# A change to a kernel

A Trainium2 kernel in Tile. Each change is traced through the code before it is run; then its result is given, and at the end why.

## The inputs

From the reference program:

~~~python
D_MODEL = 2048
BATCH = 1
SEQ = 256
DEPTH = 1
MIX_WIDTH = D_MODEL
SSM_WIDTH = MIX_WIDTH // 2
SSM_GROUP = 16
SSM_GROUPS = SSM_WIDTH // SSM_GROUP
SSM_STATE = 64
DT_MIN = 1e-3
DT_MAX = 1e-1
QK_NOPE_DIM = 128
QK_ROPE_DIM = 64
V_HEAD_DIM = 128
MLA_WIDTH = MIX_WIDTH - SSM_WIDTH
MLA_HEADS = MLA_WIDTH // V_HEAD_DIM
Q_LORA_RANK = D_MODEL // 4
KV_LORA_RANK = D_MODEL // 8
ROPE_THETA = 10000.0
Q_BLOCK = 128
IN_WIDTH = SSM_WIDTH + Q_LORA_RANK + KV_LORA_RANK + QK_ROPE_DIM
D_FF = ((8 * D_MODEL // 3 + 255) // 256) * 256
CONV_WIDTH = 3
RMS_EPS = 1e-6
kernel_name = 'hybrid_s5_mla_convffn_layer'
_first_inputs = setup_inputs
_narrow_inputs = setup_inputs
~~~

The reference program's inputs, by name, type and shape:

~~~text
x: float32 [1, 256, 2048]
positions: int32 [1, 256]
attn_norm_w: float32 [1, 2048]
w_in: float32 [1, 2048, 1856]
ssm_lambda_re: float32 [1, 64, 64]
ssm_lambda_im: float32 [1, 64, 64]
ssm_log_dt: float32 [1, 64]
ssm_b_re: float32 [1, 64, 64, 16]
ssm_b_im: float32 [1, 64, 64, 16]
ssm_c_re: float32 [1, 64, 16, 64]
ssm_c_im: float32 [1, 64, 16, 64]
ssm_d: float32 [1, 1024]
ssm_w_glu: float32 [1, 1024, 1024]
ssm_b_glu: float32 [1, 1024]
mla_q_norm_w: float32 [1, 512]
mla_w_uq: float32 [1, 512, 1536]
mla_kv_norm_w: float32 [1, 256]
mla_w_ukv: float32 [1, 256, 2048]
ssm_out_norm_w: float32 [1, 1024]
mla_out_norm_w: float32 [1, 1024]
w_out: float32 [1, 2048, 2048]
ffn_norm_w: float32 [1, 2048]
ffn_w_up: float32 [1, 2048, 11264]
ffn_conv_w: float32 [1, 3, 11264]
ffn_conv_b: float32 [1, 11264]
ffn_w_down: float32 [1, 5632, 2048]
final_norm_w: float32 [2048]
~~~

## The kernel

This version passes the check below. Parts that the changes do not touch are left out, as marked.

~~~python
import math
from contextlib import ExitStack
import numpy as np
import concourse.bass as bass
import concourse.tile as tile
from concourse import mybir
from concourse._compat import with_exitstack
from concourse.masks import make_identity
F32 = mybir.dt.float32
F32R = mybir.dt.float32r
I32 = mybir.dt.int32
AF = mybir.ActivationFunctionType
ALU = mybir.AluOpType
AX = mybir.AxisListType
PSUM = bass.MemoryType.PSUM
P = 128
STEPS = "12131330233300" + "110101101011" + "0101101010" + "111" + "1101101101101100"
T = 256
D = 2048
NPAIR = 32
EPS = 1e-6
SCALE = 192.0 ** -0.5
MAGIC = 12582912.0
# ... lines 24 to 27 left out
PIC = 3.1415925
HALF = 0.4999999
BF16 = mybir.dt.bfloat16
NEG = -(2.0 ** 126)
_PACK = [
# ... lines 33 to 38 left out
OFF = {}
# ... lines 40 to 43 left out
NPACK = _o
@with_exitstack
def layer_kernel(ctx: ExitStack, tc: tile.TileContext, pack, pos, xt, bk, w_in, w_kpe, w_uqn,
                 w_uqp, w_kn, w_v, w_glu, w_out, w_up, w_down, final_w, out):
    nc = tc.nc
    V, A, G_, PE, SP = nc.vector, nc.scalar, nc.gpsimd, nc.tensor, nc.sync
    const = ctx.enter_context(tc.tile_pool(name="const", bufs=1))
    wp = ctx.enter_context(tc.tile_pool(name="wp", bufs=3))
    r0 = ctx.enter_context(tc.tile_pool(name="r0", bufs=1, side="right"))
    psm = ctx.enter_context(tc.tile_pool(name="psm", bufs=3, space=PSUM))
    psw = ctx.enter_context(tc.tile_pool(name="psw", bufs=5, space=PSUM))
    def mm_bank():
        return psm.tile([P, 512], F32, tag="mm", name="mm")
    def wk_bank():
        return psw.tile([P, 512], F32, tag="wk", name="wk")
    def up_order(i):
        return ((0, 0), (1, 0), (0, 1), (1, 1)) if i == 0 else ((0, 0), (0, 1), (1, 0), (1, 1))
    SH, ROOM = 16, 64
    def placed(pool, shape, dtype, tag, name, sh):
        n = math.prod(shape[1:])
        t = pool.tile([P, n + ROOM], dtype, tag=tag, name=name)[:, sh:sh + n]
        if len(shape) == 2:
            return t
        names = "abc"[:len(shape) - 1]
        return t.rearrange(f"p ({' '.join(names)}) -> p {' '.join(names)}",
                           **{c: m for c, m in zip(names, shape[1:])})
    chunks = []
    u_order = [(ct, hf) for hf in range(2) for ct in range(5)] + [(ct, hf) for ct in range(5, 8) for hf in range(2)]
    KPE_AT = 8
    for i, (ct, hf) in enumerate(u_order):
        chunks.append(w_in[ct, hf])
        if i == KPE_AT:
            chunks.append(w_kpe)
    for ct in range(8, 14):
        for hf in range(2):
            chunks.append(w_in[ct, hf])
    heads_w = {"k": w_kn, "v": w_v, "qn": w_uqn, "qp": w_uqp}
    head_order = (("qn", 0), ("qn", 1), ("qp", 0), ("k", 0), ("qn", 2), ("k", 1), ("qp", 1), ("v", 0), ("qn", 3),
                  ("v", 1))
    for n, i in head_order:
        chunks.append(heads_w[n][i])
    turned = set()
    def out_chunks(half):
        for g in range(4):
            for k in range(0, 8, 2):
                turned.add(len(chunks))
                chunks.append(w_out[4 * g:4 * g + 4, half, :, 128 * k:128 * k + 256].rearrange("c p n -> p c n"))
    out_chunks(1)
    for i in range(8):
        chunks.append(w_glu[i])
    out_chunks(0)
    first_up = len(chunks)
    for i in range(44):
        for gv, hf in up_order(i):
            chunks.append(w_up[i, gv, hf])
    last_down = len(chunks) + 66
    for g in range(4):
        for i in range(22):
            chunks.append(w_down[g, i])
    raws, splits = {}, {}
    state = {"dma": 0, "prep": 0, "use": 0}
    more, extra = [], []
    PREP_AHEAD = 2
    def w_dma_to(n):
        while state["dma"] < min(n, len(chunks)):
            i = state["dma"]
            src = chunks[i]
            pool = more[0] if more and i % 5 in (1, 3) else wp
            raw = pool.tile([P, 1024], F32, tag="raw", name="raw")
            dst = raw.rearrange("p (c n) -> p c n", c=4) if i in turned else raw
            state["last"] = SP.dma_start(dst, src).ins
            raws[i] = raw
            state["dma"] += 1
    def urgent():
        return tc.high_priority(offset=200)
    def load_after(dst, src):
        with tc.issue_after(state["last"]):
            SP.dma_start(dst, src)
    def w_prep_to(n):
        while state["prep"] < min(n, len(chunks)):
            i = state["prep"]
            w_dma_to(i + 1)
            raw = raws.pop(i)
            if i == KPE_AT + 1:
                wt = wp.tile([P, 1024], F32, tag="hi", name="wt")
                V.tensor_tensor(out=wt.rearrange("p (k n) -> p k n", n=64),
                                in0=raw.rearrange("p (k n) -> p k n", n=64),
                                in1=prm("attn_w").unsqueeze(2).to_broadcast([P, 16, 64]), op=ALU.mult)
                splits[i] = (wt, None)
            else:
                if i >= last_down and (i - last_down) % 6 >= 3:
                    hi, lo = extra[(i - last_down) % 6 - 3]
                else:
                    hi = wp.tile([P, 1024], F32R, tag="hi", name="hi")
                    lo = placed(wp, [P, 1024], F32R, "lo", "lo", SH if first_up <= i < last_down - 66 else 0)
                h_, l_, r_ = hi, lo, raw
                if i in turned:
                    h_, l_ = (t.rearrange("p (k c n) -> p c k n", k=2, c=4) for t in (hi, lo))
                    r_ = raw.rearrange("p (c k n) -> p c k n", k=2, c=4)
                A.copy(h_, r_)
                V.tensor_tensor(out=l_, in0=r_, in1=h_.bitcast(F32), op=ALU.subtract)
                splits[i] = (hi, lo)
            state["prep"] += 1
            w_dma_to(i + 1 + (5 if more else 3))
    def w_next():
        i = state["use"]
        w_prep_to(i + 1 + PREP_AHEAD)
        state["use"] += 1
        return splits.pop(i)
    def mm3(ps, wh, wl, xh, xl, nk, first, last):
        for k in range(nk):
            PE.matmul(ps, wh(k), xh(k), start=(first and k == 0), stop=False)
            PE.matmul(ps, wh(k), xl(k), start=False, stop=False)
        for k in range(nk):
            PE.matmul(ps, wl(k), xh(k), start=False, stop=(last and k == nk - 1))
    def mm_wide(ps, wh, wl, xp, nk, first, last):
        n = ps.shape[-1] // 2
        for k in range(nk):
            PE.matmul(ps, wh(k), xp(k), start=(first and k == 0), stop=False)
        for k in range(nk):
            PE.matmul(ps[:, n:], wl(k), xp(k)[:, 0], start=False, stop=(last and k == nk - 1))
    def col(t, k, n=128):
        return t[:, k * n:(k + 1) * n]
    pk = const.tile([P, NPACK], F32, name="pk")
    NA0, NA1 = OFF["attn_w"][1], OFF["q_norm"][0]
    def prm(name, a=0, n=None):
        o, c = OFF[name]
        return pk[:, o + a:o + (c if n is None else a + n)]
    def quads(dtype, name):
        ts = [placed(r0, [P, 4, T], dtype, f"xh{i}", f"{name}{i}", 0) for i in range(4)]
        return lambda k: ts[k // 4][:, k % 4, :]
    xh = quads(F32R, "xh")
    xl = placed(r0, [P, 16, T], F32R, "xl", "xl", 0)
    xr = placed(r0, [P, 16, T], F32, "rA", "xr", 0)
    left1 = ExitStack()
    mid = left1.enter_context(tc.tile_pool(name="mid", bufs=1))
    cpool = left1.enter_context(tc.tile_pool(name="cpool", bufs=1))
    ssm_stack = ExitStack()
    sp = ssm_stack.enter_context(tc.tile_pool(name="sp", bufs=1))
    cA = cpool.tile([P, 2048], F32, tag="cA", name="cA")
    A.dma_start(pk[:, 0:NA0], pack[:, 0:NA0])
    spare = mid.tile([P, 2, 1024], F32R, tag="mB", name="spare")
    lead = []
    for c in range(3):
        raw = cA[:, 1024 * c:1024 * c + 1024] if c < 2 else mid.tile([P, 1024], F32, tag="mC", name="raw2")
        hl = (spare[:, 0], spare[:, 1]) if c == 0 else (wp.tile([P, 1024], F32R, tag="hi", name="hi"),
                                                        placed(wp, [P, 1024], F32R, "lo", "lo", 0))
        lead.append((raw, *hl))
    for k in range(0, 8, 2):
        SP.dma_start(xr[:, k:k + 2], xt[:, k:k + 2, :])
# ... lines 194 to 201 left out
    posi = const.tile([P, T], I32, tag="row", bufs=2, name="posi")
    epad = sp.tile([P, 8, 2, 2, 2, 16], F32, name="epad")
    clps = [sp.tile([P, 2, 4, 4, 2, 16], F32, name=f"clp{i}") for i in range(3)]
    mt = [sp.tile([P, 4, 4, 32], F32, name=f"mt{i}") for i in range(2)]
    spv = [sp.tile([P, 2, 4, 64], F32, name=f"spv{i}") for i in range(2)]
    ones = const.tile([P, P], F32, name="ones")
    V.memset(ones, 1.0)
    warm = const.tile([P, 1], F32, name="warm")
    A.activation(warm, ones[:, 0:1], AF.Square)
    wps = wk_bank()
    for _ in range(10):
        PE.matmul(wps[:, 0:128], ones, ones, start=True, stop=True)
    ident = const.tile([P, P], F32, name="ident")
    make_identity(nc, ident)
    eps_t = const.tile([P, 1], F32, name="eps_t")
    G_.memset(eps_t, EPS)
    eps4_t = const.tile([P, 1], F32, name="eps4_t")
    G_.memset(eps4_t, 4.0 * EPS)
    hpi = const.tile([P, 1], F32, name="hpi")
    G_.memset(hpi, math.pi / 2.0)
    mask = const.tile([P, P], BF16, name="mask")
    G_.memset(mask, 0.0)
    G_.affine_select(out=mask, in_=mask, pattern=[[-1, P]], compare_op=ALU.is_ge, fill=NEG,
                     base=0, channel_multiplier=1)
    identb = const.tile([P, P], BF16, name="identb")
    G_.tensor_copy(identb, ident)
    for t in [epad] + clps + mt + spv:
        G_.memset(t, 0.0)
    def flip(dst, src):
        for d, s in zip(dst, src):
            PE.transpose(d, s, ident)
    def tok_sums(parts, ps=None):
        ps = wk_bank() if ps is None else ps
        for h in range(2):
            for i, a in enumerate(parts):
                PE.matmul(ps[:, h:h + 1], a[:, 128 * h:128 * h + 128], ones[:, 0:1], start=(i == 0),
                          stop=(i == len(parts) - 1))
        return ps[:, 0:2]
    def tok_rsqrt(ps, n, eps=None):
        r = const.tile([P, 2], F32, tag="rtok", bufs=6, name="rtok")
        A.activation(r, ps, AF.Sqrt, bias=eps_t if eps is None else eps, scale=1.0 / n)
        V.reciprocal(out=r, in_=r)
        return r
    def tok_rows(r):
        ps = wk_bank()
        for h in range(2):
            PE.matmul(ps[:, 128 * h:128 * h + 128], r[:, h:h + 1].to_broadcast([P, P]), ident,
                      start=True, stop=True)
        return ps[:, :T]
    def split_scaled(hi, lo, src, w):
        A.activation(hi, src, AF.Copy, scale=w)
        V.scalar_tensor_tensor(out=lo, in0=src, scalar=w, in1=hi.bitcast(F32), op0=ALU.mult, op1=ALU.subtract)
    def x_prep(k0, n):
        for k in range(k0, k0 + n):
            split_scaled(xh(k), xl[:, k, :], xr[:, k, :], prm("attn_w", k, 1))
    xss = const.tile([P, 2, 4], F32, name="xss")
    def x_squares(g):
        for h in range(2):
            ps = wk_bank()
            flip([ps[:, 128 * c:128 * c + 128] for c in range(4)],
                 [xr[:, 4 * g + c, 128 * h:128 * h + 128] for c in range(4)])
            sq = sp.tile([P, 512], F32, tag="tv", bufs=2, name="sq")
            A.activation(sq, ps, AF.Square, accum_out=xss[:, h, g:g + 1])
    rx = const.tile([P, T], F32, name="rx")
    def wrap(dst, src, k):
        V.tensor_scalar(out=k, in0=src, scalar1=INV2PI, scalar2=MAGIC, op0=ALU.mult, op1=ALU.add)
        V.tensor_scalar(out=k, in0=k, scalar1=-MAGIC, scalar2=None, op0=ALU.add)
        yield
        V.scalar_tensor_tensor(out=dst, in0=k, scalar=-C1, in1=src, op0=ALU.mult, op1=ALU.add)
        V.scalar_tensor_tensor(out=dst, in0=k, scalar=-C2, in1=dst, op0=ALU.mult, op1=ALU.add)
        yield
        V.scalar_tensor_tensor(out=dst, in0=k, scalar=-C3, in1=dst, op0=ALU.mult, op1=ALU.add)
        V.tensor_scalar(out=dst, in0=dst, scalar1=PIC, scalar2=-PIC, op0=ALU.min, op1=ALU.max)
        yield
    NA = 288
    NW = NA + T
    cosT = const.tile([P, T], F32, name="cosT")
    sinT = const.tile([P, T], F32, name="sinT")
    pp = sp.tile([P, 2, 2, 128], F32, name="pp")
    wkk = sp.tile([P, 2, 2, 128], F32, name="wkk")
    r4 = sp.tile([P, 32], F32, name="r4")
    trn, trh, trl = (sp.tile([P, 32], F32, name=n) for n in ("trn", "trh", "trl"))
    iof = sp.tile([P, 64], F32, name="iof")
    def ssm_setup():
        big1 = mid.tile([P, 2048], F32, tag="mC", name="big1")
        big2 = placed(cpool, [P, 3072], F32, "cx", "big2", 0)
        used = [0, 0]
        def small(n):
            i = 0 if n > 500 and used[0] + n <= 2048 else 1
            t = (big1, big2)[i][:, used[i]:used[i] + n]
            used[i] += n
            assert used[1] <= 3072
            return t
        ang, angr, sn, cn = (small(NW) for _ in range(4))
        dt, lrdt, th, thr = (small(160) for _ in range(4))
        mag = small(NA)
        A.activation(dt, prm("log_dt"), AF.Exp)
        V.tensor_copy(ang[:, NA:], posi)
        V.tensor_scalar(out=ang[:, NA:], in0=ang[:, NA:], scalar1=prm("invf"), scalar2=None, op0=ALU.mult)
        V.tensor_tensor(out=lrdt, in0=prm("lam_re"), in1=dt, op=ALU.mult)
        V.tensor_tensor(out=th, in0=prm("lam_im"), in1=dt, op=ALU.mult)
        yield
        yield from wrap(thr, th, small(160))
        V.tensor_tensor(out=ang[:, 0:160].rearrange("p (l q) -> p l q", l=5),
                        in0=thr[:, 0:32].unsqueeze(1).to_broadcast([P, 5, 32]),
                        in1=prm("lpow").unsqueeze(2).to_broadcast([P, 5, 32]), op=ALU.mult)
        V.tensor_scalar(out=ang[:, 160:288], in0=thr[:, 32:160], scalar1=prm("kpow"), scalar2=None, op0=ALU.mult)
        for l in range(5):
            A.activation(mag[:, 32 * l:32 * l + 32], lrdt[:, 0:32], AF.Exp, scale=float(l))
        A.activation(mag[:, 160:288], lrdt[:, 32:160], AF.Exp, scale=prm("kpow"))
        yield
        yield from wrap(angr, ang, small(NW))
        phi = angr[:, 128:160]
        V.tensor_scalar(out=trn, in0=phi, scalar1=INV2PI, scalar2=None, op0=ALU.mult)
# ... lines 316 to 331 left out
        yield
        kr, ki = ar[:, 160:288], ai[:, 160:288]
        A.copy(wkk[:, 0, 0], kr)
        A.copy(wkk[:, 0, 1], ki)
        A.activation(wkk[:, 1, 0], ki, AF.Copy, scale=-1.0)
        A.copy(wkk[:, 1, 1], kr)
        lr, li = prm("lam_re", 0, 32), prm("lam_im", 0, 32)
        nr, den, t1, zr, zi = (small(32) for _ in range(5))
        ni = ai[:, 32:64]
        V.tensor_scalar(out=nr, in0=ar[:, 32:64], scalar1=-1.0, scalar2=None, op0=ALU.add)
        V.tensor_tensor(out=den, in0=lr, in1=lr, op=ALU.mult)
        V.tensor_tensor(out=t1, in0=li, in1=li, op=ALU.mult)
        V.tensor_tensor(out=den, in0=den, in1=t1, op=ALU.add)
        V.reciprocal(out=den, in_=den)
        yield
        V.tensor_tensor(out=zr, in0=nr, in1=lr, op=ALU.mult)
        V.tensor_tensor(out=t1, in0=ni, in1=li, op=ALU.mult)
        V.tensor_tensor(out=zr, in0=zr, in1=t1, op=ALU.add)
        V.tensor_tensor(out=zr, in0=zr, in1=den, op=ALU.mult)
        V.tensor_tensor(out=zi, in0=ni, in1=lr, op=ALU.mult)
        V.tensor_tensor(out=t1, in0=nr, in1=li, op=ALU.mult)
        V.tensor_tensor(out=zi, in0=zi, in1=t1, op=ALU.subtract)
        V.tensor_tensor(out=zi, in0=zi, in1=den, op=ALU.mult)
        yield
        pt = small(128).rearrange("p (q l) -> p q l", l=4)
        arv = ar[:, 0:128].rearrange("p (l q) -> p q l", l=4)
        aiv = ai[:, 0:128].rearrange("p (l q) -> p q l", l=4)
        zrb = zr.unsqueeze(2).to_broadcast([P, 32, 4])
        zib = zi.unsqueeze(2).to_broadcast([P, 32, 4])
        def pv(s, c):
            return pp[:, s, c].rearrange("p (q l) -> p q l", l=4)
        V.tensor_tensor(out=pv(0, 0), in0=arv, in1=zrb, op=ALU.mult)
        V.tensor_tensor(out=pt, in0=aiv, in1=zib, op=ALU.mult)
        V.tensor_tensor(out=pv(0, 0), in0=pv(0, 0), in1=pt, op=ALU.subtract)
        V.tensor_tensor(out=pv(0, 1), in0=arv, in1=zib, op=ALU.mult)
        yield
        V.tensor_tensor(out=pt, in0=aiv, in1=zrb, op=ALU.mult)
        V.scalar_tensor_tensor(out=pv(0, 1), in0=pv(0, 1), scalar=-1.0, in1=pt, op0=ALU.mult, op1=ALU.subtract)
        A.copy(pp[:, 1, 0], pp[:, 0, 1])
        V.tensor_scalar(out=pp[:, 1, 1], in0=pp[:, 0, 0], scalar1=-1.0, scalar2=None, op0=ALU.mult)
        io = sp.tile([P, 64], I32, name="io")
        G_.iota(io, pattern=[[1, 64]], base=0, channel_multiplier=0)
        G_.tensor_copy(iof, io)
        yield
    tabs = {}
    def ssm_table(b):
        if b == 0:
            tabs["t"] = placed(r0, [P, 2, NPAIR, 64], F32, "rA", "tabc", 0)
        tcos, tsin = tabs["t"][:, 0], tabs["t"][:, 1]
        def tb(name):
            return sp.tile([P, 8, 64], F32, tag="tv" if b % 2 else "tp", bufs=2, name=name)
        bs_ = slice(8 * b, 8 * b + 8)
        iob = iof.unsqueeze(1).to_broadcast([P, 8, 64])
        f, g, kk = tsin[:, 8 * b:8 * b + 8, :], tcos[:, 8 * b:8 * b + 8, :], tb("kk")
        for dst, part in ((kk, trn), (f, trh), (g, trl)):
            G_.tensor_tensor(out=dst, in0=iob, in1=part[:, bs_].unsqueeze(2).to_broadcast([P, 8, 64]), op=ALU.mult)
        yield
        V.tensor_scalar(out=kk, in0=kk, scalar1=MAGIC, scalar2=None, op0=ALU.add)
        V.tensor_scalar(out=kk, in0=kk, scalar1=-MAGIC, scalar2=None, op0=ALU.add)
        V.tensor_tensor(out=f, in0=f, in1=kk, op=ALU.subtract)
        yield
        V.tensor_tensor(out=f, in0=f, in1=g, op=ALU.add)
        V.tensor_scalar(out=f, in0=f, scalar1=HALF, scalar2=-HALF, op0=ALU.min, op1=ALU.max)
        yield
        A.activation(g, f, AF.Abs)
        A.activation(f, f, AF.Sin, scale=2.0 * math.pi)
        A.activation(g, g, AF.Sin, bias=hpi, scale=-2.0 * math.pi)
        yield
    bks, gms = {}, {}
    def ssm_load(b):
        if b < 8:
            t = sp.tile([P, 1024], F32, tag="bkt", bufs=3, name="bkt")
            load_after(t, bk[b])
            bks[b] = t
    def ssm_in_products(b):
        bkt = bks[b][:, 0:512].rearrange("p (s n h) -> p s n h", s=2, h=16)
        e1 = sp.tile([P, 2, 16, 16], F32, tag="tv", bufs=2, name="e1")
        e2 = sp.tile([P, 2, 16, 16], F32, tag="tv", bufs=2, name="e2")
        for s, e in ((0, e1), (1, e2)):
            V.tensor_tensor(out=e, in0=bkt[:, s].unsqueeze(1).to_broadcast([P, 2, 16, 16]),
                            in1=wkk[:, s, :, 16 * b:16 * b + 16].unsqueeze(3).to_broadcast([P, 2, 16, 16]),
                            op=ALU.mult)
        ev1 = e1.rearrange("p c (q g f) h -> p (c q) g f h", q=4, g=2)
        ev2 = e2.rearrange("p c (q g f) h -> p (c q) g f h", q=4, g=2)
        for g in range(2):
            V.tensor_tensor(out=epad[:, :, g, :, g, :], in0=ev1[:, :, g], in1=ev2[:, :, g], op=ALU.add)
    def ssm_in_mats(b):
        gm = sp.tile([P, 2, 4, 128], F32, tag="gm", bufs=2, name="gm")
        V.transpose(out=gm.rearrange("p c q m -> p (c q m)"),
                    in_=epad.rearrange("p a g f e h -> p (a g f e h)"))
        gms[b] = gm
    def ssm_out_mats(b, c):
# ... lines 424 to 426 left out
        m1 = sp.tile([P, 4, 4, 16], F32, tag="tm", bufs=2, name="m1")
        m2 = sp.tile([P, 4, 4, 16], F32, tag="tm", bufs=2, name="m2")
        for s, m in ((0, m1), (1, m2)):
            G_.tensor_tensor(
                out=m, in0=ci[:, s].unsqueeze(2).to_broadcast([P, 4, 4, 16]),
                in1=pp[:, s, c].rearrange("p (q l) -> p q l", l=4)[:, cb, :].unsqueeze(3)
                .to_broadcast([P, 4, 4, 16]), op=ALU.mult)
        G_.tensor_tensor(out=m1, in0=m1, in1=m2, op=ALU.add)
        for g in range(2):
            hp = slice(64 * g, 64 * g + 64)
            A.copy(clp[hp, c, :, :, g, :], m1[hp])
    uT = mid.tile([P, 8, T], F32, tag="mB", name="uT")
    u4_ = [None]
    def ssm_spread(c0):
        if c0 == 0:
            u4_[0] = mid.tile([P, 8, 4, 64], F32, tag="mC", name="u4")
        cs_ = slice(c0, c0 + 4)
        for q in range(4):
            for j in range(4):
                A.copy(u4_[0][32 * j:32 * j + 32, cs_, q, :], uT[32 * q:32 * q + 32, cs_, 64 * j:64 * j + 64])
            yield
    psvs, psks, yT = {}, {}, [None]
    def ssm_v(b):
        gm = gms.pop(b)
        psv = wk_bank().rearrange("p (c q i) -> p c q i", c=2, q=4)
        for c in range(2):
            for q in range(4):
                for g in range(2):
                    hp = slice(64 * g, 64 * g + 64)
                    PE.matmul(psv[hp, c, q], gm[:, c, q, hp], u4_[0][:, b, q, :], start=True, stop=True)
        psvs[b] = psv
    def ssm_k(b):
        clp = clps[b % 3]
        bsp = bks[b][:, 512:768].rearrange("p (c q n) -> p c q n", c=2, q=4)
        pk4 = wk_bank().rearrange("p (q n) -> p q n", q=4)
        for q in range(0, 4, 2):
            for c in range(2):
                for o in range(2):
                    PE.matmul(pk4[32 * o:32 * o + 32, q, :], bsp[:, c, q + o],
                              clp[:, c, q + o].rearrange("p l g h -> p (l g h)"),
                              start=(c == 0), stop=(c == 1))
        psks[b] = pk4
    def ssm_m(b):
        pk4 = psks.pop(b)
        ddt = bks.pop(b)[:, 768:896].rearrange("p (q n) -> p q n", q=4)
        m = mt[b % 2]
        for o in range(2):
            op_ = slice(32 * o, 32 * o + 32)
            diag = pk4[op_, 0:4:2, 0:32]
            V.tensor_tensor(out=diag, in0=diag, in1=ddt[op_, o:4:2], op=ALU.add)
        for j in range(4):
            jp = slice(32 * j, 32 * j + 32)
            for o in range(2):
                A.copy(m[jp, o:4:2, j:4, :], pk4[32 * o:32 * o + 32, 0:4:2, 0:32 * (4 - j)])
    BC = [P, 2, 4, 64]
    shs = {}
    def ssm_rot(b):
# ... lines 484 to 486 left out
        d0 = sp.tile(BC, F32, tag="d0", name="d0")
        A.copy(d0, r4[:, qs].unsqueeze(1).unsqueeze(3).to_broadcast(BC))
        G_.memset(d0[:, :, :, 0:1], 0.0)
        cb = tcos[:, qs, :].unsqueeze(1).to_broadcast(BC)
        sb = tsin[:, qs, :].unsqueeze(1).to_broadcast(BC)
        ta = sp.tile(BC, F32, tag="tv", bufs=2, name="ta")
        tb = sp.tile(BC, F32, tag="tv", bufs=2, name="tb")
# ... lines 494 to 497 left out
        sh = sp.tile(BC, F32, tag="sh", name="sh")
        def fl(t):
            return t.rearrange("p c q i -> p (c q i)")
# ... lines 501 to 503 left out
    def ssm_back(b):
        sh, cb, sb = shs.pop(b)
        tc_ = sp.tile(BC, F32, tag="tp", bufs=2, name="tc_")
        td = sp.tile(BC, F32, tag="tp", bufs=2, name="td")
        G_.tensor_tensor(out=tc_, in0=sh, in1=cb, op=ALU.mult)
        G_.tensor_tensor(out=td, in0=sh, in1=sb, op=ALU.mult)
        s = spv[b % 2]
        G_.tensor_tensor(out=s[:, 0, :, 1:64], in0=tc_[:, 0, :, 0:63], in1=td[:, 1, :, 0:63], op=ALU.subtract)
        G_.tensor_tensor(out=s[:, 1, :, 1:64], in0=td[:, 0, :, 0:63], in1=tc_[:, 1, :, 0:63], op=ALU.add)
    def ssm_y(b):
        if b == 0:
            yT[0] = mid.tile([P, 8, T], F32, tag="mB", name="yT")
# ... lines 516 to 518 left out
        for j in range(4):
            for t in range(3):
                for q in range(4):
                    w = m[:, q, j] if t == 0 else clp[:, t - 1, q, j].rearrange("p g h -> p (g h)")
                    PE.matmul(psy[32 * q:32 * q + 32, j], w, u4_[0][:, b, q, :] if t == 0 else s[:, t - 1, q, :],
                              start=(t == 0), stop=(t == 2))
        A.activation(yT[0][:, b].rearrange("p (i j) -> p j i", j=4), psy, AF.Gelu_apprx_tanh)
# ... lines 526 to 548 left out
    slots = [int(c) for c in STEPS]
    def pace():
        bg_step(slots.pop(0))
    def bg_step(n=1):
        for _ in range(n):
            while bg:
                try:
                    next(bg[0])
                    break
                except StopIteration:
                    bg.pop(0)
    def bg_finish():
        while bg:
            bg_step()
    def lead_chunks():
        for k in range(0, 8, 2):
            x_prep(k, 2)
            w = slice(128 * k, 128 * k + 256)
            for raw, hi, lo in lead:
                A.copy(hi[:, w], raw[:, w])
                V.tensor_tensor(out=lo[:, w], in0=raw[:, w], in1=hi[:, w].bitcast(F32), op=ALU.subtract)
            for c, (raw, hi, lo) in enumerate(lead):
                mm3(ups[c], lambda q: col(hi, k + q), lambda q: col(lo, k + q), lambda q: xh(k + q),
                    lambda q: xl[:, k + q, :], 2, k == 0, False)
    def u_pre(i):
        if i == 3:
            load_after(pk[:, NA0:NA1], pack[:, NA0:NA1])
            load_after(posi, pos.partition_broadcast(P))
        elif i == 5:
            ssm_load(0)
            ssm_load(1)
        elif i == 8:
            load_after(pk[:, NA1:], pack[:, NA1:])
    def u_background():
        yield from ssm_setup()
        ssm_out_mats(0, 0)
        ssm_in_products(0)
        yield
        ssm_out_mats(0, 1)
        ssm_in_mats(0)
        set_up.append(True)
        yield
        gs = [ssm_table(b) for b in range(4)]
        for _ in range(4):
            for g in gs:
                next(g)
            yield
        while not u_done:
            yield
        for c in (0, 4):
            for _ in ssm_spread(c):
                pass
            yield
        yield from ssm_main()
    def in_chunk(ps, hf):
        wh, wl = w_next()
        mm3(ps, lambda k: col(wh, k), lambda k: col(wl, k),
            lambda k: xh(8 * hf + k), lambda k: xl[:, 8 * hf + k, :], 8, hf == 0, hf == 1)
    kpe = const.tile([P, T], F32, name="kpe")
    kp = cA[:, 0:T]
    kps = cA[:, T:2 * T]
    def kpe_chunk():
        w, _ = w_next()
        kb = [wk_bank()[64 * o:64 * o + 64, :T] for o in range(2)]
        for k in range(0, 16, 2):
            for o in range(2):
                PE.matmul(kb[o], col(w, k + o, 64), xr[:, k + o, :], start=(k == 0), stop=(k == 14))
        with urgent():
            for o in range(2):
# ... lines 618 to 623 left out
    def kpe_turn():
        G_.tensor_tensor(out=kp, in0=kp, in1=cosT, op=ALU.mult)
        G_.tensor_tensor(out=kps, in0=kps, in1=sinT, op=ALU.mult)
        G_.tensor_tensor(out=kpe, in0=kp, in1=kps, op=ALU.add)
    ups = {c: mm_bank()[:, :T] for c in range(3)}
    done = []
# ... lines 630 to 632 left out
    x_prep(8, 8)
    bg.append(u_background())
    for i, (ct, hf) in enumerate(u_order):
        if i < 3:
            continue
        u_pre(i)
        if ct not in ups:
            ups[ct] = (wk_bank if ct in (3, 4) else mm_bank)()[:, :T]
        in_chunk(ups[ct], hf)
        if hf == 1:
            done.append(ct)
        for g in {3: (0, 1), 4: (2,), 5: (3,)}.get(i, ()):
            x_squares(g)
        if i == 6:
            xs = const.tile([P, 2], F32, tag="rtok", bufs=6, name="xs")
# ... lines 648 to 663 left out
    kpe_turn()
    u_done.append(True)
    chl = placed(cpool, [P, 12, T], F32R, "cx", "chl", 3 * SH)
    ch, cl = chl[:, 0:6], chl[:, 6:12]
    qpt = cpool.tile([P, 4, T], F32, name="qpt")
    csq = cA[:, 2 * T:8 * T].rearrange("p (c t) -> p c t", t=T)
    def c_tile(i, ps, w):
        split_scaled(ch[:, i], cl[:, i], ps, w)
        A.activation(csq[:, i], ps, AF.Square)
    def c_norm():
# ... lines 674 to 680 left out
        V.tensor_tensor(out=rc.rearrange("p (a h) -> p a h", a=2), in0=rc.rearrange("p (a h) -> p a h", a=2),
                        in1=rx_tok.unsqueeze(1).to_broadcast([P, 2, 2]), op=ALU.mult)
        yield
        A.copy(rkb, tok_rows(rkv))
# ... lines 685 to 687 left out
    rkb = const.tile([P, T], F32, name="rkb")
    rx2, rc = (const.tile([P, 4], F32, name=n) for n in ("rx2", "rc"))
    rqs, rqn = (const.tile([P, 2], F32, name=n) for n in ("rqs", "rqn"))
# ... lines 691 to 695 left out
    def after_chunk():
        for g in gens:
            with urgent():
                next(g, None)
        pace()
    for ct in range(8, 14):
        ps = mm_bank()[:, :T]
        for hf in range(2):
            in_chunk(ps, hf)
            after_chunk()
        with urgent():
            if ct < 12:
                c_tile(ct - 8, ps, prm("q_norm", ct - 8, 1))
            else:
                c_tile(ct - 8, ps, prm("kv_norm", ct - 12, 1))
        if ct == 13:
            gens.append(c_norm())
    qk = [placed(r0, [P, 2, 2, T], F32, f"xh{i}", f"qk{i}", 0) for i in range(4)]
    qv = placed(r0, [P, 12, T], F32, "xl", "qv", 0)
    qpe = qv[:, 0:4]
    vt = qv[:, 4:12].rearrange("p (a b) t -> p a (b t)", a=2)
    def k_chunk(i):
        wh, wl = w_next()
        for t2 in range(2):
            ps = mm_bank().rearrange("p (a t) -> p a t", a=2)
            for a in range(2):
                o = (2 * t2 + a) * 2
                mm3(ps[:, a], lambda k: col(wh, o + k), lambda k: col(wl, o + k),
                    lambda k: ch[:, 4 + k, :], lambda k: cl[:, 4 + k, :], 2, True, True)
            h = 4 * i + 2 * t2
            with urgent():
                V.tensor_tensor(out=qk[h // 2][:, 1], in0=ps, in1=rkb.unsqueeze(1).to_broadcast([P, 2, T]),
                                op=ALU.mult)
    def v_chunk(i):
        wh, wl = w_next()
        for tt in range(2):
            ps = mm_bank()
            ts_ = slice(128 * tt, 128 * tt + 128)
            for k in range(2):
                PE.matmul(ps, ch[:, 4 + k, ts_], col(wh, k, 512), start=(k == 0), stop=False)
                PE.matmul(ps, cl[:, 4 + k, ts_], col(wh, k, 512), start=False, stop=False)
                PE.matmul(ps, ch[:, 4 + k, ts_], col(wl, k, 512), start=False, stop=(k == 1))
            with urgent():
                A.activation(vt[:, tt, 512 * i:512 * i + 512], ps, AF.Copy, scale=rkv[:, tt:tt + 1])
    def q_tiles():
        wh, wl = w_next()
        ps = mm_bank().rearrange("p (a t) -> p a t", a=2)
        for a in range(2):
            mm3(ps[:, a], lambda k: col(wh, 4 * a + k), lambda k: col(wl, 4 * a + k),
                lambda k: ch[:, k, :], lambda k: cl[:, k, :], 4, True, True)
        return ps
    def qn_chunk(i):
        ps = q_tiles()
        with urgent():
            A.copy(qk[i][:, 0], ps)
    def qp_chunk(i):
        ps = q_tiles()
        with urgent():
            t1, t2 = qpt[:, 0:2], qpt[:, 2:4]
            V.tensor_tensor(out=t1, in0=ps, in1=cosT.unsqueeze(1).to_broadcast([P, 2, T]), op=ALU.mult)
            for q in range(4):
                A.copy(t2[32 * q:32 * q + 32], ps[32 * (q ^ 1):32 * (q ^ 1) + 32])
            V.tensor_tensor(out=t2, in0=t2, in1=sinT.unsqueeze(1).to_broadcast([P, 2, T]), op=ALU.mult)
            V.tensor_tensor(out=qpe[:, 2 * i:2 * i + 2, :], in0=t1, in1=t2, op=ALU.add)
    att = ExitStack()
    pp_ = att.enter_context(tc.tile_pool(name="pp_", bufs=1, side="right"))
    scr = cpool.tile([P, 2048], F32, tag="cA", name="scr")
# ... lines 763 to 765 left out
    def scratch(kind):
        o, n = ring[kind]
        turn[kind] ^= 1
        o += n * turn[kind]
        return scr[:, o:o + n]
    macc = const.tile([P, T], F32, tag="row", bufs=2, name="macc")
    sacc = const.tile([P, T], F32, tag="row", bufs=2, name="sacc")
    def acc_sq(acc, sq, first):
        if first:
            G_.tensor_copy(acc, sq)
        else:
            G_.tensor_tensor(out=acc, in0=acc, in1=sq, op=ALU.add)
    def head_scores(h):
# ... lines 779 to 784 left out
        mx = pp_.tile([P, 2], F32, tag="mx", bufs=3, name="mx")
# ... lines 786 to 788 left out
        p = pp_.tile([P, 384], F32, tag="p", bufs=3, name="p")
        sm = pp_.tile([P, 2], F32, tag="sm", bufs=3, name="sm")
# ... lines 791 to 795 left out
    def head_values(h, p, sm):
        V.reciprocal(out=sm, in_=sm)
        A.activation(p[:, 0:256], p[:, 0:256], AF.Copy, scale=sm[:, 0:1])
        A.activation(p[:, 256:384], p[:, 256:384], AF.Copy, scale=sm[:, 1:2])
        pt = wk_bank()
        for src, dst in ((256, 0), (0, 128), (128, 256)):
            PE.transpose(pt[:, dst:dst + 128], p[:, src:src + 128], ident)
        pts = scratch("pts")
        A.copy(pts, pt[:, 0:384])
        return pts
    def head_out(h, pts):
        po = wk_bank()[:, :T]
        PE.matmul(po, vt[:, 0, 128 * h:128 * h + 128], pts[:, 0:256], start=True, stop=False)
        PE.matmul(po[:, 128:256], vt[:, 1, 128 * h:128 * h + 128], pts[:, 256:384], start=False, stop=True)
        sq = scratch("sq")
        A.activation(sq, po, AF.Square)
        acc_sq(macc, sq, h == 0)
        if h % 2 == 0:
            ym[h // 2] = placed(r0, [P, 2, 2, T], F32R, f"xh{h // 2}", f"ym{h // 2}", SH)
        split_scaled(ym[h // 2][:, 0, h % 2], ym[h // 2][:, 1, h % 2], po, prm("mla_norm", h, 1))
    sc, tr = {}, {}
    def head_step(what):
        h = int(what[1])
        if what[0] == "s":
            sc[h] = head_scores(h)
        elif what[0] == "v":
            tr[h] = head_values(h, *sc.pop(h))
        else:
            head_out(h, tr.pop(h))
    chunk_of = {"k": k_chunk, "v": v_chunk, "qn": qn_chunk, "qp": qp_chunk}
    after = {3: "s0", 4: "s1", 5: "s2 v0", 6: "s3 v1", 7: "s4 o0 v2 o1", 8: "s5 v3 o2 s6 v4 o3", 9: "s7 v5 o4"}
# ... lines 827 to 835 left out
    att.close()
    hT = placed(r0, [P, 16, T], F32, "xl", "hT", 0)
    for c in range(0, 16, 4):
        load_after(hT[:, c:c + 4, :], xt[:, c:c + 4, :])
    hg = hT.rearrange("p (g c) t -> p g (c t)", g=4).rearrange("p g (h n) -> p g h n", h=2)
    def out_token(ps, src, i):
        wh, wl = w_next()
        for h in range(2):
            ts_ = slice(128 * h, 128 * h + 128)
            for s, (c, w) in enumerate(((0, wh), (1, wh), (0, wl))):
                for k in range(2):
                    PE.matmul(ps[h], src(c, 2 * i + k, ts_), col(w, k, 512), start=(i == 0 and s == 0 and k == 0),
                              stop=(i == 3 and s == 2 and k == 1))
    for g in range(4):
        ps = [mm_bank() for _ in range(2)]
        for i in range(4):
            out_token(ps, lambda c, k, ts_: ym[k // 2][:, c, k % 2, ts_], i)
            if g == 0 and i == 1:
                rm = tok_rsqrt(tok_sums([macc]), 1024)
            if i == (2 if g == 0 else 0):
                xs = [wk_bank() for _ in range(2)]
                for h in range(2):
# ... lines 858 to 868 left out
    ysp = left1.enter_context(tc.tile_pool(name="ysp", bufs=1))
    ys = ysp.tile([P, 2, 8, T], F32R, name="ys")
    yt = yT[0]
    yhl = placed(r0, [P, 2, 8, T], F32R, "rA", "yhl", 0)
    hb = const.tile([P, 8], F32, name="hb")
    V.tensor_scalar(out=hb, in0=prm("b_glu"), scalar1=0.5, scalar2=None, op0=ALU.mult)
# ... lines 875 to 878 left out
    for ct in range(8):
        wh, wl = w_next()
        ps = mm_bank()[:, :T]
        mm3(ps, lambda k: col(wh, k), lambda k: col(wl, k), lambda k: yhl[:, 0, k, :], lambda k: yhl[:, 1, k, :],
            8, True, True)
        sg = scratch("t")
# ... lines 885 to 889 left out
        split_scaled(ys[:, 0, ct, :], ys[:, 1, ct, :], sg, prm("ssm_norm", ct, 1))
    x2a = [placed(r0, [P, 2, 2, T], F32R, f"xh{i}", f"x2{i}", SH) for i in range(4)]
    x2b = placed(r0, [P, 8, 2, T], F32R, "rA", "x2b", SH)
    def x2(k):
        return x2a[k // 2][:, k % 2] if k < 8 else x2b[:, k - 8]
    hsq = const.tile([P, 2, 4], F32, name="hsq")
    def x2_turn(g):
        for c in range(0, 4, 2):
            ps = wk_bank().rearrange("p (c h t) -> p c h t", c=2, h=2)
            flip([ps[:, j, h] for j in range(2) for h in range(2)],
                 [hg[:, g, h, 128 * (c + j):128 * (c + j) + 128] for j in range(2) for h in range(2)])
            for j in range(2):
                k = 4 * g + c + j
                split_scaled(x2(k)[:, 0], x2(k)[:, 1], ps[:, j].rearrange("p h t -> p (h t)"),
                             prm("ffn_norm", k, 1))
    for g in range(4):
        ps = [mm_bank() for _ in range(2)]
        for i in range(4):
            out_token(ps, lambda c, k, ts_: ys[:, c, k, ts_], i)
            if g == 0 and i == 3:
                rs = tok_rsqrt(tok_sums([sacc]), 1024, eps4_t)
            if i == 0 and g > 0:
                x2_turn(g - 1)
        for h in range(2):
            V.scalar_tensor_tensor(out=hg[:, g, h], in0=ps[h], scalar=rs[:, h:h + 1], in1=hg[:, g, h],
                                   op0=ALU.mult, op1=ALU.add)
        for h in range(2):
            A.activation(scr[:, 512 * (h + 2):512 * (h + 2) + 512], hg[:, g, h], AF.Square,
                         accum_out=hsq[:, h, g:g + 1])
    left1.close()
    fp = ctx.enter_context(tc.tile_pool(name="fp", bufs=2))
    r2 = const.tile([P, T], F32, tag="row", bufs=2, name="r2")
    hp_ = ctx.enter_context(tc.tile_pool(name="hp_", bufs=1))
    more.append(ctx.enter_context(tc.tile_pool(name="wx", bufs=2)))
    hp_.tile([P, 3 * SH], F32, name="ahead")
    hid = [hp_.tile([P, 44, T], F32R, name=f"hid{i}") for i in range(2)]
    abuf = [fp.tile([P, 2, T + 2], F32, name=f"abuf{i}", bufs=1) for i in range(2)]
    for t in abuf:
        G_.memset(t[:, :, 0:2], 0.0)
    for i in range(44):
        pgv = [mm_bank(), wk_bank()]
        a = abuf[i % 2]
        for gv, hf in up_order(i):
            wh, wl = w_next()
            mm_wide(pgv[gv], lambda k: col(wh, k), lambda k: col(wl, k), lambda k: x2(8 * hf + k), 8,
                    hf == 0, hf == 1)
            if i == gv == hf == 0:
                x2_turn(3)
            if hf == 1:
                t = fp.tile([P, T], F32, tag=f"cv{gv}", name="low")
                A.copy(t, pgv[gv][:, T:])
                V.tensor_tensor(out=a[:, gv, 2:T + 2], in0=pgv[gv][:, 0:T], in1=t, op=ALU.add)
        if i == 0:
            hs = const.tile([P, 2], F32, tag="rtok", bufs=6, name="hs")
            V.reduce_sum(out=hs, in_=hsq, axis=AX.X)
            A.copy(r2, tok_rows(tok_rsqrt(hs, D)))
        V.tensor_tensor(out=a[:, :, 2:T + 2], in0=a[:, :, 2:T + 2], in1=r2.unsqueeze(1).to_broadcast([P, 2, T]),
                        op=ALU.mult)
        cv = []
        for gv in range(2):
            ch_ = 44 * gv + i
            t = fp.tile([P, T], F32, tag=f"cv{gv}", name="cv")
            A.activation(t, a[:, gv, 2:T + 2], AF.Identity, bias=prm("conv_b", ch_, 1),
                         scale=prm("conv_w", 176 + ch_, 1))
            V.scalar_tensor_tensor(out=t, in0=a[:, gv, 1:T + 1], scalar=prm("conv_w", 88 + ch_, 1), in1=t,
                                   op0=ALU.mult, op1=ALU.add)
            V.scalar_tensor_tensor(out=t, in0=a[:, gv, 0:T], scalar=prm("conv_w", ch_, 1), in1=t,
                                   op0=ALU.mult, op1=ALU.add)
            cv.append(t)
        A.activation(cv[0], cv[0], AF.Silu)
        G_.tensor_tensor(out=cv[0], in0=cv[0], in1=cv[1], op=ALU.mult)
        A.copy(hid[0][:, i, :], cv[0])
        G_.tensor_tensor(out=hid[1][:, i, :], in0=cv[0], in1=hid[0][:, i, :].bitcast(F32), op=ALU.subtract)
    A.activation(warm, hid[1][:, 43, 0:1].bitcast(F32), AF.Sqrt, bias=eps_t, scale=0.0)
    ho = placed(r0, [P, 2, D], F32, "rA", "ho", 0)
    fw = []
    def ho_load():
        hv = hT.rearrange("p (g c) t -> p g (c t)", g=4).rearrange("p g (h c a i) -> p h a g c i", h=2, c=4, a=4)
        for h in range(2):
            for a in range(4):
                G_.tensor_copy(ho[:, h, 512 * a:512 * a + 512].rearrange("p (g c i) -> p g c i", g=4, c=4),
                               hv[:, h, a])
    def ho_more():
        for i in range(2):
            t = placed(r0, [P, 1024], F32, f"xh{i}", f"fw{i}", 0)
            load_after(t, final_w[1024 * i:1024 * i + 1024].partition_broadcast(P))
            fw.extend([t[:, 0:512], t[:, 512:1024]])
        xw = placed(r0, [P, 4, 1024], F32R, "xl", "xw", SH)
        extra.extend([(xw[:, 0], xw[:, 1]), (xw[:, 2], xw[:, 3])])
        extra.append(tuple(placed(r0, [P, 1024], F32R, f"xh{i}", f"xw{i}", SH) for i in (2, 3)))
    ssq = const.tile([P, 2, 5], F32, name="ssq")
    rf = const.tile([P, 2, 2], F32, name="rf")
    def down(ps, h, i, w, c0=0, n=512):
        ts_ = slice(128 * h, 128 * h + 128)
        for s, (x, wk) in enumerate(((0, 0), (1, 0), (0, 1))):
            for k in range(2):
                PE.matmul(ps[:, 0:n], hid[x][:, 2 * i + k, ts_], w[wk][:, 512 * k + c0:512 * k + c0 + n],
                          start=(i == 0 and s == 0 and k == 0), stop=(i == 21 and s == 2 and k == 1))
    def down_done(ps, h, g, c0=0, n=512):
        t = ho[:, h, 512 * g + c0:512 * g + c0 + n]
        V.tensor_tensor(out=t, in0=t, in1=ps[:, 0:n], op=ALU.add)
        sq = fp.tile([P, 512], F32, tag="ot", name="fsq")
        j = g + (c0 > 0)
        A.activation(sq[:, 0:n], t, AF.Square, accum_out=ssq[:, h, j:j + 1])
        if j < 3:
            V.tensor_tensor(out=t, in0=t, in1=fw[g], op=ALU.mult)
    def finish(h, m):
# ... lines 997 to 1002 left out
        for c0, n, eng, q in ((0, 512, V, SP), (512, 512, A, A), (1536, 512, V, SP), (1024, 512, A, A)):
            t = ho[:, h, c0:c0 + n]
            if c0 == 1536:
                V.scalar_tensor_tensor(out=t, in0=t, scalar=r, in1=fw[3], op0=ALU.mult, op1=ALU.mult)
            elif eng is A:
                A.activation(t, t, AF.Copy, scale=r)
            else:
                V.tensor_scalar(out=t, in0=t, scalar1=r, scalar2=None, op0=ALU.mult)
            q.dma_start(out[128 * h:128 * h + 128, c0:c0 + n], t)
    LAG = 3
    for g in range(4):
        last = g == 3
        ps = mm_bank()
        parts = [(wk_bank(), c0, 256) for c0 in (0, 256)] if last else [(wk_bank(), 0, 512)]
        kept = {}
        def second(part, i):
            bank, c0, n = part
            down(bank, 1, i, kept[i], c0, n)
        for i in range(22):
            kept[i] = w_next()
            down(ps, 0, i, kept[i])
            if not last:
                second(parts[0], i)
                kept.pop(i)
            elif LAG <= i < 21:
                for part in parts:
                    second(part, i - LAG)
# ... lines 1030 to 1042 left out
def _layout(inp):
    f = np.float32
    def a(n):
        return np.ascontiguousarray(inp[n])
    def tile_rows(v):
        return v.reshape(-1, P).T
    lam = {}
    for n, v in (("lam_re", a("ssm_lambda_re")[0]), ("lam_im", a("ssm_lambda_im")[0]),
# ... lines 1051 to 1053 left out
        lam[n] = np.concatenate([s, np.tile(k, (4, 1))], axis=1)
    cols = {
# ... lines 1056 to 1061 left out
        "lpow": np.tile(np.arange(5, dtype=f), (P, 1)),
        "kpow": np.repeat(np.arange(4, 0, -1, dtype=f), 32)[:, None],
        "invf": np.tile((f(10000.0) ** (-np.arange(0, 64, 2, dtype=f) / f(64))).astype(f), 4)[:, None],
        "sgn": np.tile(np.repeat(np.array([-1, 1], f), 32), 2)[:, None],
    }
    pack = np.concatenate([cols[n] for n, _ in _PACK], axis=1).astype(f, copy=False)
    cri = np.stack([a("ssm_c_re")[0], a("ssm_c_im")[0]])
    bri = np.stack([a("ssm_b_re")[0], a("ssm_b_im")[0]])
    bk = np.zeros((8, P, 1024), f)
    kt = bri.reshape(2, 8, 4, 4, 32, 16).transpose(1, 4, 0, 2, 3, 5).reshape(8, 1, 32, 512)
    bk[:, :, :512] = np.tile(kt, (1, 4, 1, 1)).reshape(8, P, 512)
# ... lines 1073 to 1102 left out
def kernel(**inputs):
# ... lines 1104 to 1107 left out
    for name, v in _layout(inputs):
        v = np.ascontiguousarray(v)
        arrays[f"in_{name}_dram"] = v
        args.append(nc.dram_tensor(f"in_{name}_dram", v.shape, mybir.dt.from_np(v.dtype),
                                   kind="ExternalInput").ap())
    args.append(nc.dram_tensor("out_0_dram", (T, D), F32, kind="ExternalOutput").ap())
# ... lines 1114 to 1119 left out
~~~

## The check

Each version is built for the chip and then run in the instruction-level simulator with its race detector on. The run must end, and the outputs must be finite and agree with the reference within bounds. A version can fail by a data race, a semaphore race, a deadlock, NaN or inf, wrong values, a read of memory that it has not written, or a refusal by the build. The simulator fills memory that was never written with NaN and refuses most reads of bytes that still belong to an earlier tile. Tile gives a tile its slot at its first write; tiles of one tag take their slots in the order in which the code first writes them, while other ready work may be reordered; a deadlock over slots is found when the kernel is built.

## Change 1, to the kernel above

~~~diff
--- before.py
+++ after.py
@@ -135,7 +135,7 @@
                     hi, lo = extra[(i - last_down) % 6 - 3]
                 else:
                     hi = wp.tile([P, 1024], F32R, tag="hi", name="hi")
-                    lo = placed(wp, [P, 1024], F32R, "lo", "lo", SH if first_up <= i < last_down - 66 else 0)
+                    lo = placed(wp, [P, 1024], F32R, "lo", "lo", 8 * ((i - first_up) % 8 if first_up <= i < last_down - 66 else 0))
                 h_, l_, r_ = hi, lo, raw
                 if i in turned:
                     h_, l_ = (t.rearrange("p (k c n) -> p c k n", k=2, c=4) for t in (hi, lo))
@@ -281,7 +281,7 @@
     wkk = sp.tile([P, 2, 2, 128], F32, name="wkk")
     r4 = sp.tile([P, 32], F32, name="r4")
     trn, trh, trl = (sp.tile([P, 32], F32, name=n) for n in ("trn", "trh", "trl"))
-    iof = sp.tile([P, 64], F32, name="iof")
+    iof_ = []
     def ssm_setup():
         big1 = mid.tile([P, 2048], F32, tag="mC", name="big1")
         big2 = placed(cpool, [P, 3072], F32, "cx", "big2", 0)
@@ -353,7 +353,7 @@
         V.tensor_tensor(out=zi, in0=zi, in1=t1, op=ALU.subtract)
         V.tensor_tensor(out=zi, in0=zi, in1=den, op=ALU.mult)
         yield
-        pt = small(128).rearrange("p (q l) -> p q l", l=4)
+        pt = sp.tile([P, 128], F32, tag="pti", name="pt").rearrange("p (q l) -> p q l", l=4)
         arv = ar[:, 0:128].rearrange("p (l q) -> p q l", l=4)
         aiv = ai[:, 0:128].rearrange("p (l q) -> p q l", l=4)
         zrb = zr.unsqueeze(2).to_broadcast([P, 32, 4])
@@ -371,7 +371,8 @@
         V.tensor_scalar(out=pp[:, 1, 1], in0=pp[:, 0, 0], scalar1=-1.0, scalar2=None, op0=ALU.mult)
         io = sp.tile([P, 64], I32, name="io")
         G_.iota(io, pattern=[[1, 64]], base=0, channel_multiplier=0)
-        G_.tensor_copy(iof, io)
+        iof_.append(sp.tile([P, 128], F32, tag="pti", name="iof")[:, 0:64])
+        G_.tensor_copy(iof_[0], io)
         yield
     tabs = {}
     def ssm_table(b):
@@ -381,7 +382,7 @@
         def tb(name):
             return sp.tile([P, 8, 64], F32, tag="tv" if b % 2 else "tp", bufs=2, name=name)
         bs_ = slice(8 * b, 8 * b + 8)
-        iob = iof.unsqueeze(1).to_broadcast([P, 8, 64])
+        iob = iof_[0].unsqueeze(1).to_broadcast([P, 8, 64])
         f, g, kk = tsin[:, 8 * b:8 * b + 8, :], tcos[:, 8 * b:8 * b + 8, :], tb("kk")
         for dst, part in ((kk, trn), (f, trh), (g, trl)):
             G_.tensor_tensor(out=dst, in0=iob, in1=part[:, bs_].unsqueeze(2).to_broadcast([P, 8, 64]), op=ALU.mult)
@@ -576,6 +577,7 @@
             load_after(posi, pos.partition_broadcast(P))
         elif i == 5:
             ssm_load(0)
+        elif i == 14:
             ssm_load(1)
         elif i == 8:
             load_after(pk[:, NA1:], pack[:, NA1:])
@@ -929,10 +931,18 @@
     for i in range(44):
         pgv = [mm_bank(), wk_bank()]
         a = abuf[i % 2]
+        pair = []
         for gv, hf in up_order(i):
-            wh, wl = w_next()
-            mm_wide(pgv[gv], lambda k: col(wh, k), lambda k: col(wl, k), lambda k: x2(8 * hf + k), 8,
-                    hf == 0, hf == 1)
+            if i < 22:
+                wh, wl = w_next()
+                mm_wide(pgv[gv], lambda k: col(wh, k), lambda k: col(wl, k), lambda k: x2(8 * hf + k), 8,
+                        hf == 0, hf == 1)
+            elif hf == 0:
+                pair = [w_next(), w_next()]
+                for k in range(16):
+                    PE.matmul(pgv[gv], col(pair[k // 8][0], k % 8), x2(k), start=(k == 0), stop=False)
+                for k in range(16):
+                    PE.matmul(pgv[gv][:, T:], col(pair[k // 8][1], k % 8), x2(k)[:, 0], start=False, stop=(k == 15))
             if i == gv == hf == 0:
                 x2_turn(3)
             if hf == 1:
~~~

### Trace

1. The hunks, in order.
 - `w_prep_to`: the `lo` view of up chunks (tag "lo", pool `wp`) starts at `8 * ((i - first_up) % 8)` instead of 16.
 - `iof` is no longer made up front; a list `iof_` stands in its place.
 - `pt` leaves `small(128)` for a new tag "pti" in `sp` (bufs=1, 128 floats).
 - `iof` becomes the second tile of "pti", sliced to 64 columns and filled by `G_.tensor_copy`.
 - `ssm_table` reads `iof_[0]`.
 - `u_pre` moves `ssm_load(1)` from i == 5 to i == 14 (tag "bkt", bufs=3).
 - The up loop takes two weight chunks at a time for i >= 22: 16 wide matmuls, then 16 half-width ones. Tags "hi", "lo", "raw", "mm" and "wk" are touched.

2. Does the shifted `lo` leave its tile? The tile has 1024 + 64 = 1088 columns. The conditional sits inside the multiplication, so the shift is 0, 8, ..., 56 for up chunks and 0 for others. At 56 the view is [56, 1080), within 1088. The start is a multiple of 32 bytes, so F32R element alignment holds. `n` stays 1024, and `l_` and `col(wl, k)` use the same view, so every byte read is written by that chunk's subtract. `last_down - 66` is the first down index, since `last_down` was set before the down chunks were appended. Turned chunks all lie below `first_up`. Closed by 1080 <= 1088.

3. Can `pt` and `iof` in one slot collide? `pt` is first written by `V.tensor_tensor(out=pt, in0=aiv, in1=zib...)`, read by the subtract, rewritten after the yield, and last read by `scalar_tensor_tensor(... in1=pt ...)`. Only then is `iof` made, and `G_.tensor_copy(iof_[0], io)` is its first write. The slot passes on once every access to `pt` has finished, and Tile puts the wait on GpSimd. `pt` needs nothing from `iof`, so there is no cycle. The int32 to fp32 copy is unchanged, on SBUF operands.
 `io` is written by iota in the preceding Pool instruction; the Trainium skill warns that a Pool read of partitions another core wrote needs a wait. Here each core copies the partitions it wrote itself, and Tile tracks the dependency.

4. Is `iof_[0]` there when read? `gs = [ssm_table(b) ...]` is built after `yield from ssm_setup()` ends, and the generator bodies run later still. The append precedes them. Columns 0:64 are written whole, and only those are broadcast. Removing 128 from `small` only lowers `used`; the assertion gets easier.

5. Space. "pti" takes 512 bytes where `iof` took 256, so growth is 256 bytes. With the attention pool also open:
 - `wp`: 3 * (4096 + 4096 + 4352) = 37632.
 - `r0`: 17408 + 16640 + 16640 = 50688.
 - `mid` and `cpool`: 16384 + 8192 + 12544 + 4096 = 41216.
 - `sp`: about 64512 before the change.
 - `const`: about 12950, part of it estimated because `_PACK` is left out.
 - `pp_`: about 4800.
 The sum is about 211800 against about 212800, and about 212050 after the change. It fits on the printed lines with roughly 800 bytes left; left-out lines of `ssm_rot` could hold further tiles, which keeps a small doubt.

6. Is `bks[1]` present before it is used? `u_order` has 10 + 6 = 16 entries and the loop skips i < 3, so i == 14 is reached. The `elif` order (5, 14, 8) does not matter, since the values are distinct. Printed uses before `u_done` are `ssm_in_products(0)` and `ssm_out_mats(0, ...)`, both block 0. `ssm_main` is left out, but `while not u_done: yield` stands before it, and `u_done.append(True)` follows the whole loop. The DMA takes one of three "bkt" slots; `issue_after(state["last"])` ties it to an earlier SP load, which does not depend on it. Readers of the tile wait for DMA completion through Tile. No missing write and no cycle.

7. Chunk order in the pair. For i >= 1 `up_order` is (0,0),(0,1),(1,0),(1,1). At hf == 0 two chunks are taken, (i,gv,0) and (i,gv,1); at hf == 1 neither branch takes any and the evacuation runs. Each i uses four, as before. For k = 0, 7, 8, 15 the weights are pair[0] col 0, pair[0] col 7, pair[1] col 0, pair[1] col 7, with x2(0), x2(7), x2(8), x2(15). This matches `x2(8 * hf + k)`.

8. Accumulation. The old order was hi 0-7, lo 0-7, hi 8-15, lo 8-15 in one bank; the new one is hi 0-15, lo 0-15. The sole `start=True` covers all 512 columns, clearing and then setting their bits, so every later matmul adds. By the Trainium skill's PSUM page, `last_mm` has no effect on the bits. `ps[:, T:]` with T = 256 equals the old `ps[:, n:]`. Moving operands are 2 x 256 = 512 and 256 columns, within one bank. The two halves are added after evacuation: same terms, only reordered.

9. Can the double `w_next()` deadlock the three slots? Let the pair start at u = 88 (i = 22). Chunks 88 and 89 are already prepared, counted from `first_up`. The first call prepares 90 into the slot of 87, whose matmuls are traced. The second prepares 91 into the slot of 88, whose matmuls are traced afterwards.
 So `A.copy` for 91 waits for matmuls of 88. Do those need 91? They need hi/lo of 88, later 89, x2 and the PSUM bank. None depends on 91, even if ScalarE and VectorE stop in order at that preparation, since the work for 88 and 89 was traced earlier. Hi of 88 is free after k = 7; its lo after the second loop's k = 7.
 For gv = 1, taking 90 prepares 92 (slot of 89), and taking 91 prepares 93 (slot of 90). The matmuls need 90 and 91 only; 91 needs 88 gone, which the gv = 0 matmuls ensure. The last pair of i = 43 is 174 and 175; it prepares down chunks 0 and 1 by the same pattern. No cycle.

10. Could 91 overwrite 88 before it is read? Release depends on all accessors, later-traced ones included, and the write of 91 gets its slot only then. That closes the race.

11. Raw buffers. Preparing 91 issues DMAs through 96; the five raws 92-96 take three `wp` slots and two `wx` slots by i % 5. The DMA of 96 waits for the preparation of 91, which waits for PE work on 88. That chain runs backwards only.

12. Banks: "mm" has 3 and "wk" 5, one each per i; evacuations of earlier i are traced before the new pair. Within an i, the copy of pgv[0] follows its last matmul and pgv[1] is another bank, so Tile's bank waits hold.

13. Weighing. No certain fault was found. The riskiest new access is preparing chunk u+3 into chunk u's slot before u's matmuls are traced; it closes because those matmuls need only u and u+1, both prepared. The remaining doubts are the thin space margin and left-out background lines. The forecast is a pass.

Verdict before the run: it passes the check (chance of passing: 86 in 100).

### Result

The version passed the check. It also gave the right result on a Trainium2 chip.

## Why change 1 passed

A near version deadlocked:

~~~text
DeadlockException: Deadlock detected!
Tile d0_1479 (needed by I-1480, InstTensorCopy from kernel.py::489) is waiting for a slot of tag 'd0' (without tag= or offset=, a tile's tag is its name) of pool 'sp' (bufs=1); all of that tag's slots are held by d0_1240.
Tile iof_680 (needed by I-681, InstTensorCopy from kernel.py::375) is waiting for a slot of tag 'io' of pool 'sp' (bufs=1); all of that tag's slots are held by io_678.
Tile m2_1847 (needed by I-1849, InstTensorTensor from kernel.py::431) is waiting for a slot of tag 'tm' of pool 'sp' (bufs=2); all of that tag's slots are held by m1_1725, m1_1846.
[cut]
~~~

From that version to this one:

~~~diff
--- before.py
+++ after.py
@@ -354,5 +354,5 @@
         V.tensor_tensor(out=zi, in0=zi, in1=den, op=ALU.mult)
         yield
-        pt = sp.tile([P, 128], F32, tag="io", name="pt").rearrange("p (q l) -> p q l", l=4)
+        pt = sp.tile([P, 128], F32, tag="pti", name="pt").rearrange("p (q l) -> p q l", l=4)
         arv = ar[:, 0:128].rearrange("p (l q) -> p q l", l=4)
         aiv = ai[:, 0:128].rearrange("p (l q) -> p q l", l=4)
@@ -372,5 +372,5 @@
         io = sp.tile([P, 64], I32, name="io")
         G_.iota(io, pattern=[[1, 64]], base=0, channel_multiplier=0)
-        iof_.append(sp.tile([P, 128], F32, tag="io", name="iof")[:, 0:64])
+        iof_.append(sp.tile([P, 128], F32, tag="pti", name="iof")[:, 0:64])
         G_.tensor_copy(iof_[0], io)
         yield
~~~

The easiest place to break is the new one-slot tag in `sp`. `pt` and `iof` share "pti" (bufs=1), and `G_.tensor_copy(iof_[0], io)` is the first write of `iof`. By then the last reader of `pt`, the `V.scalar_tensor_tensor(... in1=pt ...)` before `io` is made, is already in the code. It needs nothing from `iof`, so the slot passes on. `io` keeps its own slot, since `sp.tile([P, 64], I32, name="io")` has no tag and its tag is therefore its name.

The near version put `pt` and `iof` under tag "io", which `io` already holds by name. The copy then needs a slot for its output while its own input holds the only one, and `io` cannot be released before that copy reads it. The message names this pair: `iof_680`, needed by I-681, waits for tag 'io', "held by io_678". The entries for `d0` and `tm` are likely followers, because all of that work comes behind the stuck copy or its readers.

The deciding rule is that tiles of one tag share its slots, an untagged tile's tag being its name. The message states the naming part, and the check's text gives a tile its slot at its first write.

The paired up chunks hold too: preparing chunk u+3 waits only for products of chunk u, which need u and u+1, both prepared.

The trace in hindsight. The forecast was right. Step 3 decided it: the last read of `pt` stands before the first write of `iof`, with no need running back. It did not say that `io`, the input of that copy, must lie outside the shared tag, though step 1 gave "pti" only `pt` and `iof`. Steps 9 to 11 hold on recount: 88 and 89 ready, 91 into the slot of 88, raws 92 to 96 in three plus two slots.

Step 5 rested partly on an estimate of `const` and `pp_`, and step 6 on the unseen `ssm_main`. The passed build settles the space doubt, and the passed simulator run the left-out background lines for the checker. The correct chip result is a separate run.

To carry over. When a tile is moved to a shared tag with bufs=1, list every tile of that tag, untagged tiles of that name included, and check that no instruction first writes one of them while reading another.
